# A change to a kernel

A Trainium2 kernel in raw Bass for eight cores. Each change is traced through the code before it is run; then its result is given, and at the end why.

## The inputs

From the reference program:

~~~python
D_MODEL = 1024
BATCH = 4
SEQ = 4096
DEPTH = 1
N_Q_HEADS = 8
N_KV_HEADS = 2
HEAD_DIM = 64
ATTN_WIDTH = N_Q_HEADS * HEAD_DIM
KV_WIDTH = N_KV_HEADS * HEAD_DIM
WINDOW = 128
BLOCK = 128
ROPE_DIM = HEAD_DIM // 4
ROPE_THETA = 500000.0
SSM_WIDTH = D_MODEL // 2
SSM_GROUP = 16
N_SSM_GROUPS = SSM_WIDTH // SSM_GROUP
SSM_STATE = 64
N_DIRS = 2
DT_MIN = 1e-3
DT_MAX = 1e-1
MIX_WIDTH = ATTN_WIDTH + SSM_WIDTH
IN_WIDTH = ATTN_WIDTH + 2 * KV_WIDTH + SSM_WIDTH
D_FF = 2816
CONV_WIDTH = 3
EPS = 1e-6
F32 = jnp.float32
def setup_inputs(seed: int = 0) -> dict:
    key = jax.random.key(seed)
    ks = jax.random.split(key, 24)
    G, P, C = N_SSM_GROUPS, SSM_STATE, SSM_GROUP
    nrm = lambda k, shape: jax.random.normal(k, shape, dtype=F32)
    x = nrm(ks[0], (BATCH, SEQ, D_MODEL))
    norm_mix_g = 1.0 + 0.02 * nrm(ks[1], (DEPTH, D_MODEL))
    w_in = nrm(ks[2], (DEPTH, D_MODEL, IN_WIDTH)) * D_MODEL ** -0.5
    n_idx = jnp.arange(P, dtype=F32)
    a_re = -0.5 + 0.01 * nrm(ks[3], (DEPTH, N_DIRS, G, P))
    a_im = math.pi * n_idx + 0.01 * nrm(ks[4], (DEPTH, N_DIRS, G, P))
    log_step = jax.random.uniform(ks[5], (DEPTH, N_DIRS, G), dtype=F32,
                                  minval=math.log(DT_MIN), maxval=math.log(DT_MAX))
    b_re = nrm(ks[6], (DEPTH, N_DIRS, G, P, C)) * (2.0 * C) ** -0.5
    b_im = nrm(ks[7], (DEPTH, N_DIRS, G, P, C)) * (2.0 * C) ** -0.5
    c_re = nrm(ks[8], (DEPTH, N_DIRS, G, C, P)) * P ** -0.5
    c_im = nrm(ks[9], (DEPTH, N_DIRS, G, C, P)) * P ** -0.5
    d_skip = 0.5 * nrm(ks[10], (DEPTH, G, C))
    w_glu = nrm(ks[11], (DEPTH, SSM_WIDTH, SSM_WIDTH)) * SSM_WIDTH ** -0.5
    sink = 0.5 * nrm(ks[12], (DEPTH, N_Q_HEADS))
    norm_attn_g = 1.0 + 0.02 * nrm(ks[13], (DEPTH, ATTN_WIDTH))
    norm_ssm_g = 1.0 + 0.02 * nrm(ks[14], (DEPTH, SSM_WIDTH))
    w_out = nrm(ks[15], (DEPTH, MIX_WIDTH, D_MODEL)) * MIX_WIDTH ** -0.5
    norm_ffn_g = 1.0 + 0.02 * nrm(ks[16], (DEPTH, D_MODEL))
    w_up = nrm(ks[17], (DEPTH, D_MODEL, 2 * D_FF)) * D_MODEL ** -0.5
    conv_w = nrm(ks[18], (DEPTH, CONV_WIDTH, 2 * D_FF)) * CONV_WIDTH ** -0.5
    conv_b = 0.02 * nrm(ks[19], (DEPTH, 2 * D_FF))
    w_down = nrm(ks[20], (DEPTH, D_FF, D_MODEL)) * D_FF ** -0.5
    norm_final_g = 1.0 + 0.02 * nrm(ks[21], (D_MODEL,))
    return {"x": x, "norm_mix_g": norm_mix_g, "w_in": w_in, "a_re": a_re, "a_im": a_im,
            "log_step": log_step, "b_re": b_re, "b_im": b_im, "c_re": c_re, "c_im": c_im,
            "d_skip": d_skip, "w_glu": w_glu, "sink": sink, "norm_attn_g": norm_attn_g,
            "norm_ssm_g": norm_ssm_g, "w_out": w_out, "norm_ffn_g": norm_ffn_g, "w_up": w_up,
            "conv_w": conv_w, "conv_b": conv_b, "w_down": w_down, "norm_final_g": norm_final_g}
~~~

## The kernel

This version passes the check below. Parts that the changes do not touch are left out, as marked.

~~~python
import contextlib
import numpy as np
import concourse.bass as bass
import concourse.mybir as mybir
from concourse.bass_utils import run_bass_kernel_spmd
F32 = mybir.dt.float32
BF16 = mybir.dt.bfloat16
I32 = mybir.dt.int32
ALU = mybir.AluOpType
AF = mybir.ActivationFunctionType
ADD, SUB, MUL, MIN, MAX = ALU.add, ALU.subtract, ALU.mult, ALU.min, ALU.max
D = 1024
# ... lines 13 to 21 left out
TWO_PI = float(2.0 * np.pi)
PI = float(np.pi)
# ... lines 24 to 32 left out
    def note(self, sem, key, by=1):
# ... lines 34 to 39 left out
class Area:
    def __init__(self, nc, lo_kb, hi_kb):
        self.nc, self.cur = nc, SB_BASE + int(lo_kb * 1024)
        self.hi = min(SB_END, SB_BASE + int(hi_kb * 1024))
    def alloc(self, name, shape, dt):
        nbytes = int(np.prod(shape[1:])) * (2 if dt == BF16 else 4)
        nbytes = (nbytes + 63) // 64 * 64
        assert self.cur + nbytes <= self.hi, (name, shape, self.cur, nbytes, self.hi)
        t = self.nc.alloc_sbuf_tensor_at(name, list(shape), dt, offset=self.cur)
        self.cur += nbytes
        return t
    def pair(self, name, shape, dt, n=2):
        return [self.alloc(f"{name}{i}", shape, dt) for i in range(n)]
# ... lines 53 to 59 left out
        before, self.emptied[i] = self.emptied[i], emptied_by
# ... lines 61 to 63 left out
def build_once(known):
# ... lines 65 to 69 left out
    pos_d = din("pos", [1, 513])
    win_d = din("w_in", [D, 1280])
    gains_d = din("gains", [1, 3584])
    gcol_d = din("gcol", [128, 12])
    are_d = din("are", [128, 32])
    aim_d = din("aim", [128, 32])
    ls_d = din("ls", [128, 32])
# ... lines 77 to 82 left out
    sink_d = din("sink", [1, 8])
    wout_d = din("w_out", [D, D])
    wup_d = din("w_up", [D, 2 * DFF])
    cw_d = din("cw", [128, 3 * 44])
    cb_d = din("cb", [128, 44])
    wdn_d = din("w_down", [DFF, D])
    ident_d = din("ident", [128, 128])
    rmat_d = din("rmat", [128, 128])
    ifr_d = din("ifr", [128, 1])
    msk_d = din("msk", [128, 256])
    sidx_d = din("sidx", [1, 256])
# ... lines 94 to 101 left out
    def semaphore(name):
        return stack.enter_context(nc.semaphore(name))
    pe_done, dve_done, act_done, pool_done = (semaphore(n) for n in ("pe_done", "dve_done", "act_done", "pool_done"))
# ... lines 105 to 107 left out
    def dve_up(*key):
        return ev.note("dve", key)
# ... lines 110 to 115 left out
    def dve_at(*key):
        return ev.at("dve", key)
    def act_at(*key):
        return ev.at("act", key)
# ... lines 120 to 122 left out
    ident_f = fixed.alloc("ident_f", [128, 128], F32)
    ident = fixed.alloc("ident", [128, 128], BF16)
    rmat_f = fixed.alloc("rmat_f", [128, 128], F32)
    rmat = fixed.alloc("rmat", [128, 128], BF16)
    msk_f = fixed.alloc("msk_f", [128, 256], F32)
    msk = fixed.alloc("msk", [128, 256], BF16)
    ifr = fixed.alloc("ifr", [128, 1], F32)
    esink = fixed.alloc("esink", [128, 8], F32)
    cw = fixed.alloc("cw", [128, 132], F32)
    cb = fixed.alloc("cb", [128, 44], F32)
    epsc = fixed.alloc("epsc", [128, 1], F32)
    onec = fixed.alloc("onec", [128, 1], F32)
    step = fixed.alloc("step", [128, 4], F32)
    gcol = fixed.alloc("gcol", [128, 12], F32)
    nst = fixed.alloc("nst", [128, 3, 32], F32)
    stat = fixed.alloc("stat", [128, 128], F32)
    bbar = Area(nc, 5.5, 9.5).alloc("bbar", [128, 2, 512], F32)
    g_fin = Area(nc, 5.5, 9.5).alloc("g_fin", [128, D], F32)
    ncraw = Area(nc, 9.5, 13.5).alloc("ncraw", [128, 2, 512], F32)
    wglu_bf = Area(nc, 9.5, 13.5).alloc("wglu_bf", [128, 4, 512], BF16)
    braw = Area(nc, 13.5, 17.5).alloc("braw", [128, 2, 512], F32)
# ... lines 144 to 147 left out
    prm_area = Area(nc, 196.25, 207.8)
    prm = prm_area.alloc("prm", [128, 21, 32], F32)
    (P_ARE, P_AIM, P_DT, P_ER, P_TH, P_C, P_S, P_LR, P_LI, P_T0, P_T1, P_T2, P_CR, P_CI, P_R16, P_T3,
     P_T4, P_T5, P_T6, P_T7, P_F16) = range(21)
    pri = prm_area.alloc("pri", [128, 32], I32)
    PW = prm_area.alloc("PW", [128, 2, 32, 17], F32)
    sidx = prm_area.alloc("sidx", [128, 256], F32)
    Cbf = prm_area.alloc("Cbf", [128, 2, 32, 16], BF16)
    def P(i):
# ... lines 157 to 163 stand in the diff
    cosT = pj.pair("cosT", [128, 512], F32)
    sinT = pj.pair("sinT", [128, 512], F32)
    rta = pj.alloc("rta", [128, 512], F32)
    rtb = pj.alloc("rtb", [128, 512], F32)
    qst = pj.pair("qst", [128, 4, 512], BF16)
    kst = pj.pair("kst", [128, 512], BF16)
    vst = [Area(nc, lo, lo + 2).alloc(f"vst{i}", [128, 4, 130], BF16) for i, lo in enumerate((17.5, 51.5))]
    ma = Area(nc, 19.5, 51.5)
    Mc = ma.pair("Mc", [128, 2, 4, 2, 16, 16], BF16, 4)
# ... lines 173 to 180 left out
    ang = sc.alloc("ang", [128, 4, 256], F32)
# ... lines 182 to 184 left out
    angb = an_area.alloc("angb", [128, 513], F32)
    angi = an_area.alloc("angi", [128, 513], I32)
    angs = an_area.pair("angs", [128, 513], F32)
    mm = Area(nc, 180.25, 196.25).pair("mm", [128, 4, 256], F32, 4)
# ... lines 189 to 220 left out
    TW = 410
# ... lines 222 to 229 left out
    x2 = fd.pair("x2", [128, D], F32)
    yo = fd.pair("yo", [128, D], F32)
# ... lines 232 to 235 left out
    pst = Banks([wide[:, i, :] for i in (4, 5)])
    ps_s = Banks([wide[:, 2 * i:2 * i + 2, :] for i in range(2)])
    psq = Banks([wide[:, i, :] for i in (4, 5)])
# ... lines 239 to 244 stand in the diff
    Yg_out = [semaphore(f"Yg_out{i}") for i in range(NYG)]
    ys_in = semaphore("ys_in")
    w_late = semaphore("w_late")
# ... lines 248 to 254 stand in the diff
    k_out = [semaphore(f"k_out{i}") for i in range(2)]
    v_out = [semaphore(f"v_out{i}") for i in range(2)]
    qkv_in = semaphore("qkv_in")
    xc_in = [semaphore(f"xc_in{i}") for i in range(3)]
    wst_late = semaphore("wst_late")
    g_late = semaphore("g_late")
    x1_out = [semaphore(f"x1_out{i}") for i in range(3)]
    wub_in = [semaphore(f"wub_in{i}") for i in range(4)]
    wdn_in = semaphore("wdn_in")
    wdn_late = semaphore("wdn_late")
    x1r_in = [semaphore(f"x1r_in{i}") for i in range(2)]
    y_out = [semaphore(f"y_out{i}") for i in range(2)]
# ... lines 267 to 271 left out
    def tensor_program(pe):
# ... lines 273 to 290 left out
        def rotated(g, c):
            nn = qkv_tiles(g) * 128
            rows = 128 if c == 0 else 32
            src = qst[g % 2][:, 0, 0:nn] if c == 0 else kst[g % 2][:, 0:nn]
            pr = place["r", g, c] = f_bank("dve", "rtb", g, c)
            pe.wait_ge(act_done, act_at("q", g, c))
            pe.matmul(pr[0:rows, 0:nn], rmat[:, 0:rows], src, start=True, stop=True).then_inc(pe_done, pe_up("r", g, c))
        for j in range(4):
            turned_tile(0, j)
        for g in range(8):
            hT = hTs[g % 2]
            nn = qkv_tiles(g) * 128 if g < NQKV_G else 0
            if g:
                pe.wait_ge(act_done, act_at("hT", g, 0 if g <= NQKV_G else 2))
                pe.wait_ge(dve_done, dve_at("hT", g, 1 if g <= NQKV_G else 3))
            if nn:
                for c in (0, 4):
                    pf = place["q", g, c] = f_bank("dve", "rta", g, c)
                    for k in range(8):
                        if g == 0 and c == 0:
                            if k == 0:
                                pe.wait_ge(act_done, act_at("hT", 0, 2))
# ... lines 313 to 355 left out
        def turned_weights(c):
            M = Mc[c]
            for d in range(2):
                pe.wait_ge(dve_done, dve_at("M", c, d))
                for hf in range(2):
                    pb = place["wb", c, d, hf] = b_bank("act", "wb", c, d, hf)
                    for i in range(8):
                        q, ri, sub = 2 * hf + i // 4, i // 2 % 2, i % 2
# ... lines 364 to 427 left out
        def outputs(c):
            pe.wait_ge(dve_done, dve_at("P", c, 1))
            pe.wait_ge(act_done, act_at("T0", c, 1))
            U, T, W = Ub[c % 2], Tt[c % 2], Wc[c]
# ... lines 432 to 521 left out
        def mixed_out(n, hf):
# ... lines 523 to 526 left out
            for k in (4, 5, 6, 7, 0, 1, 2, 3):
                if k == 0 and hf == 0:
                    pe.wait_ge(act_done, act_at("mixT", n))
# ... lines 530 to 563 left out
        pe.wait_ge(act_done, act_at("h2T", 16))
        pe.wait_ge(pool_done, pool_at("h2T0"))
        for p in range(NPAIR):
            for t in range(NT):
                t0 = t * TW
# ... lines 569 to 585 left out
                    ins = pe.matmul(pf[:], actT[:, p, n * 128:(n + 1) * 128], wdn[p][:, hf * 512:(hf + 1) * 512],
                                    start=(p == 0), stop=(p == NPAIR - 1))
                ins.then_inc(pe_done, pe_up("dn", n, hf))
# ... lines 589 to 599 stand in the diff
            v.wait_ge(dve_done, ev.count["dve"])
        def tt(out, a, b, op, *key):
            v.tensor_tensor(out=out, in0=a, in1=b, op=op).then_inc(dve_done, dve_up(*key))
        def ts(out, a, s1, s2, op0, op1, *key):
# ... lines 604 to 707 stand in the diff
            ap = PW[:, ri, 16 * d + 4 * c:16 * d + 4 * c + 4, lo:lo + 16]
            return qkc(ap if up else ap[:, :, ::-1], 3)
        def coeff(t, ri, d, c):
            at = 256 * d + 64 * c
            return qkc(t[:, ri, at:at + 64].rearrange("p (q c) -> p q c", c=16), 2)
        mk = [m[:].rearrange("p q (k c) -> p q k c", c=16) for m in mm]
        def to_states(c, d, ri):
            lr, li = power(0, d, c, 0, d == 1), power(1, d, c, 0, d == 1)
            br, bi = coeff(bbar, ri, d, c), coeff(bbar, 1 - ri, d, c)
            ta, tb = mk[2 * ri], mk[2 * ri + 1]
            settled()
            tt(ta, lr, br, MUL, "M_a", c, d, ri)
            tt(tb, li, bi, MUL, "M_b", c, d, ri)
            after("M_b", c, d, ri)
            tt(Mc[c][:, d, :, ri, :, :], ta, tb, ADD if ri else SUB, *(("M", c, d) if ri else ("M_r", c, d)))
        def from_states(c):
            for d in range(2):
# ... lines 725 to 727 left out
                lr, li = power(0, d, c, 1, d == 0), power(1, d, c, 1, d == 0)
# ... lines 729 to 738 left out
        def norm_group(g):
            gs = slice(4 * g, 4 * g + 4)
            v.wait_ge(act_done, act_at("rms", g))
            v.reciprocal(out=nst[:, 2, gs], in_=nst[:, 1, gs]).then_inc(dve_done, dve_up("rstd", g))
# ... lines 743 to 747 left out
        def odd_transposed(g, j):
# ... lines 749 to 751 left out
            v.tensor_copy(out=hTs[g % 2][:, :, j * 128:(j + 1) * 128],
                          in_=place["tr", g, j][:].rearrange("p (k t) -> p k t", k=8)).then_inc(dve_done, dve_up("hT", g, j))
# ... lines 754 to 762 left out
        def rotated(g, c):
            n, rows = qkv_tiles(g) * 128, slice(0, 128 if c == 0 else 32)
            out = qst[g % 2][rows, 0, 0:n] if c == 0 else kst[g % 2][rows, 0:n]
            v.wait_ge(act_done, act_at("q", g, c))
            if c == 0:
                after("sinT", g)
# ... lines 769 to 771 left out
                after("rot", g, 0)
            tt(rta[rows, 0:n], place["q", g, c][rows, 0:n], cosT[g % 2][rows, 0:n], MUL, "rta", g, c)
            v.wait_ge(pe_done, pe_at("r", g, c))
# ... lines 775 to 815 stand in the diff
            if d == 0:
                br, bi = bu_ps[0][:, :, 0:n], bu_ps[1][:, :, 0:n]
            else:
                br, bi = bu_ps[0][:, :, ::-1], bu_ps[1][:, :, ::-1]
            m = [t[:, :, 0:n] for t in mm]
            v.wait_ge(act_done, act_at("tab", c, d))
            v.wait_ge(pe_done, pe_at("bu", c, d, 0))
            settled()
            tt(m[0], br, cs[:], MUL, "mm", c, d, 0)
# ... lines 825 to 832 left out
            for ri in range(2):
                after("wr" if ri == 0 else "wi", c, d)
                for q in range(4):
                    rho = prm[:, P_R16, 16 * d + 4 * c + q:16 * d + 4 * c + q + 1].to_broadcast([128, n])
                    v.tensor_tensor_scan(out=mm[2 * ri + 1][:, q, 0:n], data0=rho, data1=mm[2 * ri][:, q, 0:n], initial=0.0,
                                         op0=MUL, op1=ADD).then_inc(dve_done, dve_up("z", c, d, ri, q))
# ... lines 839 to 857 left out
        v.wait_ge(act_done, act_at("u", 7, 3))
        v.memset(Pr[0][:, :, :, 0:1], 0.0).then_inc(dve_done, dve_up("Pr0"))
        v.memset(skips[:], 0.0).then_inc(dve_done, dve_up("skips0"))
        v.memset(Ew[:], 0.0).then_inc(dve_done, dve_up("Ew0"))
        after("Ew0")
        v.tensor_copy(out=Ew[:, 112:240], in_=ident[:]).then_inc(dve_done, dve_up("Ew"))
        v.wait_ge(b_in, 96)
        for e in range(2):
            rows = slice(64 * e, 64 * e + 16)
# ... lines 867 to 872 stand in the diff
            if c < 3:
                from_states(c + 1)
        def masked(n):
            for kb in (n - 1, n + 1):
                if kb >= 0:
                    m = msk[:, 0:128] if kb == n - 1 else msk[:, 128:256]
                    pt = PT[n % 2][kb - n + 1][:].rearrange("p g (j t) -> p (g j) t", j=4)
                    v.wait_ge(act_done, act_at("p", n, kb))
                    tt(pt, pt, m.unsqueeze(1).to_broadcast([128, 8, 128]), MUL, "p", n, kb)
        def attended(n):
            h = n % 2
            for g in range(2):
# ... lines 885 to 889 left out
                v.reciprocal(out=rd, in_=rd).then_inc(dve_done, dve_up("rden", n, g))
# ... lines 891 to 896 left out
            v.scalar_tensor_tensor(out=mixed[h][:], in0=attn[h][:], scalar=1.0, in1=attn[h][:], op0=MUL, op1=MUL,
                                   accum_out=bst[:, B_SQA, n:n + 1]).then_inc(dve_done, dve_up("sqa", n))
        def attn_mixed(n):
            h = n % 2
            v.wait_ge(act_done, act_at("rsa", n))
            stt(mixed[h][:], attn[h][:], bst[:, B_RSA, n:n + 1], g_att[:], MUL, MUL, "mixa", n)
        def gated(t):
            w = min(64, NO - 64 * t)
            for co in range(4):
                v.wait_ge(act_done, act_at("sig", t, co))
# ... lines 907 to 909 left out
        def residual(n):
# ... lines 911 to 915 left out
            for hf in range(2):
                v.wait_ge(pe_done, pe_at("x1", n, hf))
                cols = slice(hf * 512, (hf + 1) * 512)
                stt(x1[i][:, cols], place["x1", n, hf][:], bst[:, B_RS, n:n + 1], xc[i][:, cols], MUL, ADD, "x1", n, hf)
        def normed_residual(n):
            v.wait_ge(act_done, act_at("rsf", n))
# ... lines 922 to 928 stand in the diff
            gated(t)
            if t == 1:
                v.wait_ge(wst_late, 16)
                for k in range(4):
                    ts(wout_bf[:, 4 + k, :], wst_ssm[:, k, :], gcol[:, k:k + 1], None, MUL, ALU.bypass, "wout", k)
# ... lines 934 to 944 left out
        for p in range(NPAIR):
            for t in range(NT):
                n = min(TW, T_OWN - t * TW)
                i = (p * NT + t) % NC
                for gv in range(2):
                    ch = gv * NPAIR + p
                    c, pf = cv[i][gv], place["up", p, t, gv]
                    v.wait_ge(act_done, act_at("tap1", p, t, gv))
# ... lines 953 to 955 left out
        def sums(n):
            h = n % 2
            v.wait_ge(x1r_in[h], 16 * (n // 2 + 1))
            if n >= 2:
                v.wait_ge(act_done, act_at("sqo", n - 2))
# ... lines 961 to 966 left out
        def normed_sums(n):
            h = n % 2
            s = stat4(28 + n % 4)
            v.wait_ge(act_done, act_at("sqo", n))
            ts(s[:, 1:2], s[:, 0:1], 1.0 / D, EPS, MUL, ADD, "mso", n)
            v.wait_ge(act_done, act_at("rmso", n))
            v.reciprocal(out=s[:, 3:4], in_=s[:, 2:3]).then_inc(dve_done, dve_up("rstdo", n))
# ... lines 974 to 983 left out
    def scalar_program(a):
        def after(*key):
# ... lines 986 to 1003 stand in the diff
                if g:
# ... lines 1005 to 1010 stand in the diff
            if g >= 2:
                a.wait_ge(pe_done, pe_at(*(("v", g - 2, qkv_tiles(g - 2) - 1) if g - 2 < NQKV_G else ("u", g - 2, 3))))
            act(hTs[g % 2][:, :, j * 128:(j + 1) * 128], place["tr", g, j][:].rearrange("p (k t) -> p k t", k=8), AF.Copy,
                "hT", g, j)
        def stored(g, c):
            nn = qkv_tiles(g) * 128
            if g >= 2 and c == 0:
                a.wait_ge(q_out[g % 2], 16 * (g // 2))
# ... lines 1019 to 1030 stand in the diff
                stored(g, 0)
                stored(g, 4)
            for c in range(4):
                a.wait_ge(pe_done, pe_at("u", g, c))
                act(uJ[:, c, :, g * 64:(g + 1) * 64], place["u", g, c][:].rearrange("p (n j) -> p j n", j=8), AF.Copy,
# ... lines 1036 to 1038 left out
            if g < NQKV_G:
# ... lines 1040 to 1048 left out
                for j in range(qkv_tiles(g)):
                    a.wait_ge(pe_done, pe_at("v", g, j))
                    act(vst[g % 2][:, j, :].rearrange("p (g d) -> p g d", g=2)[:, :, 0:64],
                        place["v", g, j][:, 0:128].rearrange("p (g d) -> p g d", g=2), AF.Copy, "v", g, j)
            if g < 6:
                squares(g + 2)
        def turns(c, d):
# ... lines 1056 to 1061 stand in the diff
            after("turns_a", c, d, 3)
            act(angn[:, :, 0:n], ang[:, :, 0:n], AF.Copy, "turns_i", c, d)
            after("turns_i", c, d)
            act(angf[:, :, 0:n], angn[:, :, 0:n], AF.Copy, "turns", c, d)
# ... lines 1066 to 1076 left out
        def to_states(c, d):
            if c:
                a.wait_ge(pe_done, pe_at("bu", c - 1, d, 1))
            for hf in range(2):
                a.wait_ge(pe_done, pe_at("wb", c, d, hf))
                act(WB[d][:, 2 * hf:2 * hf + 2, :, :, :].rearrange("p q r s x -> p (q r s x)"), place["wb", c, d, hf][:], AF.Copy,
                    "wb", c, d, hf)
        def within(c):
# ... lines 1085 to 1092 left out
            T = Tt[c % 2]
# ... lines 1094 to 1107 left out
        a.wait_ge(dve_done, dve_at("ncraw"))
# ... lines 1109 to 1140 left out
        def power_of(out, in_, key, n, scale, bias=None):
# ... lines 1142 to 1213 left out
        for p in range(NPAIR):
            for t in range(NT):
# ... lines 1216 to 1219 left out
                for gv in range(2):
                    ch = gv * NPAIR + p
                    a.wait_ge(pe_done, pe_at("up", p, t, gv))
                    act(cv[k % NC][gv][:, 0:n], place["up", p, t, gv][:, 1:n + 1], AF.Identity, "tap1", p, t, gv,
                        scale=cw[:, 44 + ch:45 + ch], bias=cb[:, ch:ch + 1])
# ... lines 1225 to 1227 left out
        for n in range(16):
# ... lines 1229 to 1231 left out
            if n:
                after("sqo", n - 1)
            act(jk[:], x2[h][:], AF.Square, "sqo", n, accum_out=s[:, 0:1])
# ... lines 1235 to 1240 stand in the diff
            n, sp = qkv_tiles(gr), gr % 2
            cols = slice(gr * 512, gr * 512 + n * 128)
            g.wait_ge(dve_done, dve_at("rot", gr, 4))
            if gr == 0:
                g.wait_ge(pool_done, pool_at("vst", 1))
            g.wait_ge(act_done, act_at("v", gr, n - 1))
# ... lines 1247 to 1249 left out
            g.dma_start(out=vs_d[:, gr * 4:gr * 4 + n, :], in_=vst[sp][:, 0:n, :]).then_inc(v_out[sp], 16)
# ... lines 1251 to 1255 left out
        def fraction(c, d):
            n = NC16 if d == 0 else 256
            g.wait_ge(act_done, act_at("turns", c, d))
            g.tensor_tensor(out=ang[:, :, 0:n], in0=ang[:, :, 0:n], in1=angf[:, :, 0:n], op=SUB).then_inc(
# ... lines 1260 to 1272 left out
        g.wait_ge(act_done, act_at("Cbf", 1))
# ... lines 1274 to 1294 left out
        g.wait_ge(act_done, act_at("rsf", 16))
# ... lines 1296 to 1298 left out
        for p in range(NPAIR):
            for t in range(NT):
# ... lines 1301 to 1308 left out
                g.wait_ge(act_done, act_at("silu", p, t))
                g.wait_ge(dve_done, dve_at("tap2", p, t, 1))
                g.tensor_tensor(out=actT[:, p, t * TW:t * TW + n], in0=cv[k % NC][0][:, 0:n], in1=cv[k % NC][1][:, 0:n],
                                op=MUL).then_inc(pool_done, pool_up("actT", p, t))
        g.wait_ge(pe_done, pe_at("up", NPAIR - 1, NT - 1, 1))
# ... lines 1314 to 1328 stand in the diff
                if gr:
                    s.wait_ge(dve_done, dve_at("hb", gr - 1, j))
# ... lines 1331 to 1347 stand in the diff
            for c in range(4):
                s.dma_start(out=us_d[c * 128:(c + 1) * 128, :, 64 * g0:64 * g1], in_=uJ[:, c, :, 64 * g0:64 * g1]).then_inc(
                    u_out, 16)
# ... lines 1351 to 1360 left out
        for e in range(2):
            s.dma_start(out=dskc[64 * e:64 * e + 16, :], in_=dsk_d[:, :]).then_inc(b_in, 16)
# ... lines 1363 to 1371 left out
        for c in range(4):
            if c == 1:
                s.wait_ge(dve_done, dve_at("bbar"))
                s.dma_start(out=g_ffn[:], in_=gains_d[:, G_FFN:G_FFN + D].partition_broadcast(128)).then_inc(gains_in, 16)
                s.dma_start(out=g_att[:], in_=gains_d[:, G_ATT:G_ATT + 512].partition_broadcast(128)).then_inc(gains_in, 16)
            if c == 3:
# ... lines 1378 to 1387 left out
                s.dma_start(out=g_fin[:], in_=gains_d[:, G_FIN:G_FIN + D].partition_broadcast(128)).then_inc(g_late, 16)
            for g in range(8):
                s.wait_ge(act_done, act_at("gelu", c, g))
# ... lines 1391 to 1400 left out
        s.wait_ge(act_done, act_at("gelu", 3, 7))
# ... lines 1402 to 1431 left out
def _consts():
# ... lines 1433 to 1439 left out
    ifr = np.zeros((128, 1), np.float32)
    base = np.power(np.float32(500000.0), -np.arange(8, dtype=np.float32) / np.float32(8.0)).astype(np.float32)
    for r in range(128):
        ifr[r, 0] = base[r % 8] / np.float32(TWO_PI)
    kk = np.arange(128)[:, None]
    qq = np.arange(128)[None, :]
    msk = np.concatenate([(kk >= qq), (kk <= qq)], axis=1).astype(np.float32)
    return ident, rmat, ifr, msk
_NC_CACHE = {}
def _prep_inputs(inp, dbg=False):
    f = lambda a: np.ascontiguousarray(np.asarray(a, dtype=np.float32))
    x = f(inp["x"])
    w_in = f(inp["w_in"][0])
# ... lines 1453 to 1457 left out
    ident, rmat, ifr, msk = _consts()
# ... lines 1459 to 1463 left out
    shared = dict(
        w_in=w_in_r, gains=np.ascontiguousarray(gains),
        gcol=np.ascontiguousarray(np.concatenate([f(inp["norm_ssm_g"][0]).reshape(4, 128),
# ... lines 1467 to 1469 left out
        cb=np.ascontiguousarray(f(inp["conv_b"][0]).reshape(44, 128).T),
        w_down=f(inp["w_down"][0]), ident=ident, rmat=rmat, ifr=ifr, msk=msk,
        sidx=np.arange(256, dtype=np.float32)[None, :])
# ... lines 1473 to 1479 left out
    for h in range(2):
# ... lines 1481 to 1483 left out
        per_half.append(dict(
            are=ep(a_re[sl]), aim=ep(a_im[sl]), ls=ep(lst[sl]),
            bre=ep_b(b_re[sl]), bim=ep_b(b_im[sl]), cre=ep_c(c_re[sl]), cim=ep_c(c_im[sl]),
            cw=np.ascontiguousarray(cwh.reshape(3, 44, 128).transpose(2, 0, 1).reshape(128, 132)),
# ... lines 1488 to 1512 left out
~~~

## The check

Each version is built for the chip and then run in the instruction-level simulator with its race detector on. The run must end, and the outputs must be finite and agree with the reference within bounds. A version can fail by a data race, a semaphore race, a deadlock, NaN or inf, wrong values, a read of memory that it has not written, or a refusal by the build. The simulator fills memory that was never written with NaN and refuses most reads of bytes that still belong to an earlier tile.

## Change 1, to the kernel above

~~~diff
--- before.py
+++ after.py
@@ -157,7 +157,8 @@
         return prm[:, i, :]
     pj = Area(nc, 87.5, 180.25)
     w_in_bf = pj.alloc("w_in_bf", [128, 8, 1280], BF16)
-    wst = pj.pair("wst", [128, 1280], F32) + Area(nc, 180.25, 190.25).pair("wst_", [128, 1280], F32)
+    wst = (pj.pair("wst", [128, 1280], F32) + Area(nc, 180.25, 190.25).pair("wst_", [128, 1280], F32)
+           + Area(nc, 55.5, 75.5).pair("wstu", [128, 1280], F32, 4))
     xts = pj.pair("xt", [128, D], F32, 4)
     hbs = pj.pair("hb", [128, D], BF16, 4)
     hTs = pj.pair("hT", [128, 8, 512], BF16)
@@ -239,6 +240,8 @@
     psb = Banks([nc.alloc_psum_tensor(f"psb{i}", [128, 1024], BF16) for i in range(2)])
     place = {}
     const_in = semaphore("const_in")
+    late_in = semaphore("late_in")
+    log_in = semaphore("log_in")
     mask_in = semaphore("mask_in")
     u_out = semaphore("u_out")
     U_in = [semaphore(f"U_in{i}") for i in range(2)]
@@ -248,7 +251,7 @@
     gains_in = semaphore("gains_in")
     param_in = semaphore("param_in")
     b_in = semaphore("b_in")
-    wst_in = [semaphore(f"wst_in{i}") for i in range(4)]
+    wst_in = [semaphore(f"wst_in{i}") for i in range(8)]
     pos_in = semaphore("pos_in")
     xt_in = [semaphore(f"xt_in{i}") for i in range(4)]
     q_out = [semaphore(f"q_out{i}") for i in range(2)]
@@ -589,11 +592,9 @@
     def vector_program(v):
         v.memset(epsc[:], EPS).then_inc(dve_done, dve_up("epsc"))
         v.memset(onec[:], 1.0).then_inc(dve_done, dve_up("onec"))
-        v.wait_ge(const_in, 16 * 7)
+        v.wait_ge(const_in, 16 * 3)
         v.tensor_copy(out=ident[:], in_=ident_f[:]).then_inc(dve_done, dve_up("ident"))
         v.tensor_copy(out=rmat[:], in_=rmat_f[:]).then_inc(dve_done, dve_up("rmat"))
-        v.wait_ge(mask_in, 16)
-        v.tensor_copy(out=msk[:], in_=msk_f[:]).then_inc(dve_done, dve_up("msk"))
         def after(*key):
             v.wait_ge(dve_done, dve_at(*key))
         def settled():
@@ -604,104 +605,6 @@
             v.tensor_scalar(out=out, in0=a, scalar1=s1, scalar2=s2, op0=op0, op1=op1).then_inc(dve_done, dve_up(*key))
         def stt(out, a, s, b, op0, op1, *key):
             v.scalar_tensor_tensor(out=out, in0=a, scalar=s, in1=b, op0=op0, op1=op1).then_inc(dve_done, dve_up(*key))
-        v.wait_ge(pos_in, 16)
-        ts(angb[:], angb[:], ifr[:, 0:1], None, MUL, ALU.bypass, "an")
-        after("an")
-        v.tensor_copy(out=angi[:], in_=angb[:]).then_inc(dve_done, dve_up("an_i"))
-        after("an_i")
-        tt(angb[:], angb[:], angi[:], SUB, "an_r")
-        v.wait_ge(act_done, act_at("dt"))
-        settled()
-        tt(P(P_T0), P(P_ARE), P(P_DT), MUL, "are_dt")
-        settled()
-        tt(P(P_TH), P(P_AIM), P(P_DT), MUL, "th")
-        settled()
-        ts(P(P_T1), P(P_TH), 1.0 / TWO_PI, None, MUL, ALU.bypass, "turns")
-        settled()
-        v.tensor_copy(out=pri[:], in_=P(P_T1)).then_inc(dve_done, dve_up("turns_i"))
-        settled()
-        v.tensor_copy(out=P(P_T2), in_=pri[:]).then_inc(dve_done, dve_up("turns_f"))
-        settled()
-        stt(P(P_T1), P(P_T2), -TWO_PI, P(P_TH), MUL, ADD, "ang")
-        settled()
-        ts(P(P_T1), P(P_T1), PI, -PI, MIN, MAX, "ang2")
-        settled()
-        tt(P(P_T4), P(P_ARE), P(P_ARE), MUL, "are2")
-        settled()
-        tt(P(P_T5), P(P_AIM), P(P_AIM), MUL, "aim2")
-        settled()
-        tt(P(P_T4), P(P_T4), P(P_T5), ADD, "lam2")
-        settled()
-        v.reciprocal(out=P(P_T3), in_=P(P_T4)).then_inc(dve_done, dve_up("rlam2"))
-        settled()
-        ts(P(P_T4), P(P_TH), 16.0 / TWO_PI, None, MUL, ALU.bypass, "f16")
-        settled()
-        v.tensor_copy(out=pri[:], in_=P(P_T4)).then_inc(dve_done, dve_up("f16_i"))
-        settled()
-        v.tensor_copy(out=P(P_T5), in_=pri[:]).then_inc(dve_done, dve_up("f16_f"))
-        settled()
-        tt(P(P_F16), P(P_T4), P(P_T5), SUB, "F16")
-        v.wait_ge(act_done, act_at("an_h"))
-        tt(angs[1][:], angs[1][:], angs[1][:], MUL, "an_h2")
-        after("an_h2")
-        ts(cosT[0][:], angs[1][:, 0:512], -2.0, 1.0, MUL, ADD, "cosT", 0)
-        ts(step[:, 1:2], angs[1][:, 512:513], -2.0, 1.0, MUL, ADD, "step_c")
-        v.tensor_copy(out=step[:, 0:1], in_=angs[0][:, 512:513]).then_inc(dve_done, dve_up("step_s"))
-        ts(step[:, 2:3], angs[0][:, 512:513], -1.0, None, MUL, ALU.bypass, "step_n")
-        v.tensor_copy(out=sinT[0][:], in_=angs[0][:, 0:512]).then_inc(dve_done, dve_up("sinT", 0))
-        v.wait_ge(act_done, act_at("half_sin"))
-        settled()
-        tt(P(P_T2), P(P_T2), P(P_T2), MUL, "half_sin2")
-        settled()
-        ts(P(P_C), P(P_T2), -2.0, 1.0, MUL, ADD, "cos")
-        settled()
-        tt(P(P_LR), P(P_ER), P(P_C), MUL, "lr")
-        settled()
-        tt(P(P_LI), P(P_ER), P(P_S), MUL, "li")
-        settled()
-        tt(P(P_T4), P(P_ER), P(P_ER), MUL, "r2")
-        settled()
-        tt(P(P_T4), P(P_T4), P(P_T4), MUL, "r4")
-        settled()
-        tt(P(P_T4), P(P_T4), P(P_T4), MUL, "r8")
-        settled()
-        tt(P(P_R16), P(P_T4), P(P_T4), MUL, "r16")
-        settled()
-        ts(P(P_T0), P(P_LR), -1.0, None, ADD, ALU.bypass, "lr1")
-        settled()
-        tt(P(P_T1), P(P_T0), P(P_ARE), MUL, "c1")
-        settled()
-        tt(P(P_T2), P(P_LI), P(P_AIM), MUL, "c2")
-        settled()
-        tt(P(P_T1), P(P_T1), P(P_T2), ADD, "c3")
-        settled()
-        tt(P(P_CR), P(P_T1), P(P_T3), MUL, "cr")
-        settled()
-        tt(P(P_T1), P(P_LI), P(P_ARE), MUL, "c4")
-        settled()
-        tt(P(P_T2), P(P_T0), P(P_AIM), MUL, "c5")
-        settled()
-        tt(P(P_T1), P(P_T1), P(P_T2), SUB, "c6")
-        settled()
-        tt(P(P_CI), P(P_T1), P(P_T3), MUL, "ci")
-        settled()
-        v.memset(PW[:, 0, :, 0:1], 1.0).then_inc(dve_done, dve_up("pw00"))
-        v.memset(PW[:, 1, :, 0:1], 0.0).then_inc(dve_done, dve_up("pw01"))
-        v.tensor_copy(out=PW[:, 0, :, 1], in_=P(P_LR)).then_inc(dve_done, dve_up("pw10"))
-        v.tensor_copy(out=PW[:, 1, :, 1], in_=P(P_LI)).then_inc(dve_done, dve_up("pw", 1))
-        pwt = [hTs[1][:, k, :].bitcast(F32) for k in range(4)]
-        for k in (1, 2, 4, 8):
-            ar, ai = PW[:, 0, :, 1:k + 1], PW[:, 1, :, 1:k + 1]
-            br, bi = (PW[:, ri, :, k:k + 1].to_broadcast([128, 32, k]) for ri in range(2))
-            s0, s1, s2, s3 = (t[:, 0:32 * k].rearrange("p (q k) -> p q k", k=k) for t in pwt)
-            settled()
-            tt(s0, ar, br, MUL, "pw_a", k)
-            tt(s1, ai, bi, MUL, "pw_b", k)
-            tt(s2, ar, bi, MUL, "pw_c", k)
-            tt(s3, ai, br, MUL, "pw_d", k)
-            settled()
-            tt(PW[:, 0, :, k + 1:2 * k + 1], s0, s1, SUB, "pw_r", k)
-            tt(PW[:, 1, :, k + 1:2 * k + 1], s2, s3, ADD, "pw", 2 * k)
         def qkc(ap, ax):
             return ap.unsqueeze(ax).to_broadcast([128, 4, 16, 16])
         def power(ri, d, c, lo, up):
@@ -775,41 +678,158 @@
             tt(rtb[rows, 0:n], place["r", g, c][rows, 0:n], sinT[g % 2][rows, 0:n], MUL, "rtb", g, c)
             after("rtb", g, c)
             tt(out, rta[rows, 0:n], rtb[rows, 0:n], ADD, "rot", g, c)
+        def positions():
+            v.wait_ge(pos_in, 32)
+            ts(angb[:], angb[:], ifr[:, 0:1], None, MUL, ALU.bypass, "an")
+            after("an")
+            v.tensor_copy(out=angi[:], in_=angb[:]).then_inc(dve_done, dve_up("an_i"))
+            after("an_i")
+            tt(angb[:], angb[:], angi[:], SUB, "an_r")
+        def rates():
+            v.wait_ge(param_in, 32)
+            v.wait_ge(act_done, act_at("dt"))
+            settled()
+            tt(P(P_T0), P(P_ARE), P(P_DT), MUL, "are_dt")
+            settled()
+            tt(P(P_TH), P(P_AIM), P(P_DT), MUL, "th")
+            settled()
+            ts(P(P_T1), P(P_TH), 1.0 / TWO_PI, None, MUL, ALU.bypass, "turns")
+            settled()
+            v.tensor_copy(out=pri[:], in_=P(P_T1)).then_inc(dve_done, dve_up("turns_i"))
+            settled()
+            v.tensor_copy(out=P(P_T2), in_=pri[:]).then_inc(dve_done, dve_up("turns_f"))
+            settled()
+            stt(P(P_T1), P(P_T2), -TWO_PI, P(P_TH), MUL, ADD, "ang")
+            settled()
+            ts(P(P_T1), P(P_T1), PI, -PI, MIN, MAX, "ang2")
+            settled()
+            tt(P(P_T4), P(P_ARE), P(P_ARE), MUL, "are2")
+            settled()
+            tt(P(P_T5), P(P_AIM), P(P_AIM), MUL, "aim2")
+            settled()
+            tt(P(P_T4), P(P_T4), P(P_T5), ADD, "lam2")
+            settled()
+            v.reciprocal(out=P(P_T3), in_=P(P_T4)).then_inc(dve_done, dve_up("rlam2"))
+            settled()
+            ts(P(P_T4), P(P_TH), 16.0 / TWO_PI, None, MUL, ALU.bypass, "f16")
+            settled()
+            v.tensor_copy(out=pri[:], in_=P(P_T4)).then_inc(dve_done, dve_up("f16_i"))
+            settled()
+            v.tensor_copy(out=P(P_T5), in_=pri[:]).then_inc(dve_done, dve_up("f16_f"))
+            settled()
+            tt(P(P_F16), P(P_T4), P(P_T5), SUB, "F16")
+        def first_tables():
+            v.wait_ge(act_done, act_at("an_h"))
+            tt(angs[1][:], angs[1][:], angs[1][:], MUL, "an_h2")
+            after("an_h2")
+            ts(cosT[0][:], angs[1][:, 0:512], -2.0, 1.0, MUL, ADD, "cosT", 0)
+            ts(step[:, 1:2], angs[1][:, 512:513], -2.0, 1.0, MUL, ADD, "step_c")
+            v.tensor_copy(out=step[:, 0:1], in_=angs[0][:, 512:513]).then_inc(dve_done, dve_up("step_s"))
+            ts(step[:, 2:3], angs[0][:, 512:513], -1.0, None, MUL, ALU.bypass, "step_n")
+            v.tensor_copy(out=sinT[0][:], in_=angs[0][:, 0:512]).then_inc(dve_done, dve_up("sinT", 0))
+        def transition():
+            v.wait_ge(act_done, act_at("half_sin"))
+            settled()
+            tt(P(P_T2), P(P_T2), P(P_T2), MUL, "half_sin2")
+            settled()
+            ts(P(P_C), P(P_T2), -2.0, 1.0, MUL, ADD, "cos")
+            settled()
+            tt(P(P_LR), P(P_ER), P(P_C), MUL, "lr")
+            settled()
+            tt(P(P_LI), P(P_ER), P(P_S), MUL, "li")
+            settled()
+            tt(P(P_T4), P(P_ER), P(P_ER), MUL, "r2")
+            settled()
+            tt(P(P_T4), P(P_T4), P(P_T4), MUL, "r4")
+            settled()
+            tt(P(P_T4), P(P_T4), P(P_T4), MUL, "r8")
+            settled()
+            tt(P(P_R16), P(P_T4), P(P_T4), MUL, "r16")
+            settled()
+            ts(P(P_T0), P(P_LR), -1.0, None, ADD, ALU.bypass, "lr1")
+            settled()
+            tt(P(P_T1), P(P_T0), P(P_ARE), MUL, "c1")
+            settled()
+            tt(P(P_T2), P(P_LI), P(P_AIM), MUL, "c2")
+            settled()
+            tt(P(P_T1), P(P_T1), P(P_T2), ADD, "c3")
+            settled()
+            tt(P(P_CR), P(P_T1), P(P_T3), MUL, "cr")
+            settled()
+            tt(P(P_T1), P(P_LI), P(P_ARE), MUL, "c4")
+            settled()
+            tt(P(P_T2), P(P_T0), P(P_AIM), MUL, "c5")
+            settled()
+            tt(P(P_T1), P(P_T1), P(P_T2), SUB, "c6")
+            settled()
+            tt(P(P_CI), P(P_T1), P(P_T3), MUL, "ci")
+            settled()
+        def powers():
+            v.memset(PW[:, 0, :, 0:1], 1.0).then_inc(dve_done, dve_up("pw00"))
+            v.memset(PW[:, 1, :, 0:1], 0.0).then_inc(dve_done, dve_up("pw01"))
+            v.tensor_copy(out=PW[:, 0, :, 1], in_=P(P_LR)).then_inc(dve_done, dve_up("pw10"))
+            v.tensor_copy(out=PW[:, 1, :, 1], in_=P(P_LI)).then_inc(dve_done, dve_up("pw", 1))
+            pwt = [t[:, h:h + 256] for t in (rta, rtb) for h in (0, 256)]
+            for k in (1, 2, 4, 8):
+                ar, ai = PW[:, 0, :, 1:k + 1], PW[:, 1, :, 1:k + 1]
+                br, bi = (PW[:, ri, :, k:k + 1].to_broadcast([128, 32, k]) for ri in range(2))
+                s0, s1, s2, s3 = (t[:, 0:32 * k].rearrange("p (q k) -> p q k", k=k) for t in pwt)
+                settled()
+                tt(s0, ar, br, MUL, "pw_a", k)
+                tt(s1, ai, bi, MUL, "pw_b", k)
+                tt(s2, ar, bi, MUL, "pw_c", k)
+                tt(s3, ai, br, MUL, "pw_d", k)
+                settled()
+                tt(PW[:, 0, :, k + 1:2 * k + 1], s0, s1, SUB, "pw_r", k)
+                tt(PW[:, 1, :, k + 1:2 * k + 1], s2, s3, ADD, "pw", 2 * k)
+        def scaled_inputs():
+            v.wait_ge(b_in, 64)
+            ts(ncraw[:], ncraw[:], -1.0, None, MUL, ALU.bypass, "ncraw")
+            def v3(ap):
+                return ap.rearrange("p (a c) -> p a c", c=16)
+            def bc(ap):
+                return ap.unsqueeze(2).to_broadcast([128, 32, 16])
+            t0, t1, t2, t3 = (v3(m[:].rearrange("p q n -> p (q n)")[:, 0:512]) for m in mm)
+            tt(t0, v3(braw[:, 0, :]), bc(P(P_CR)), MUL, "bb_a")
+            tt(t1, v3(braw[:, 1, :]), bc(P(P_CI)), MUL, "bb_b")
+            tt(t2, v3(braw[:, 1, :]), bc(P(P_CR)), MUL, "bb_c")
+            tt(t3, v3(braw[:, 0, :]), bc(P(P_CI)), MUL, "bb_d")
+            after("bb_d")
+            tt(v3(bbar[:, 0, :]), t0, t1, SUB, "bb_r")
+            tt(v3(bbar[:, 1, :]), t2, t3, ADD, "bbar")
+        def weights_scaled(kc):
+            v.wait_ge(wst_in[kc], 16)
+            ts(w_in_bf[:, kc, :], wst[kc][:], gcol[:, 4 + kc:5 + kc], None, MUL, ALU.bypass, "w_in", kc)
         norm_group(0)
         odd_transposed(0, 1)
+        weights_scaled(1)
         odd_transposed(0, 3)
-        for kc in (1, 3, 5, 7):
-            v.wait_ge(wst_in[kc % 4], 16 * (kc // 4 + 1))
-            ts(w_in_bf[:, kc, :], wst[kc % 4][:], gcol[:, 4 + kc:5 + kc], None, MUL, ALU.bypass, "w_in", kc)
-        v.wait_ge(b_in, 64)
-        v.wait_ge(act_done, act_at("w_in", 6))
-        after("w_in", 7)
-        ts(ncraw[:], ncraw[:], -1.0, None, MUL, ALU.bypass, "ncraw")
-        def v3(ap):
-            return ap.rearrange("p (a c) -> p a c", c=16)
-        def bc(ap):
-            return ap.unsqueeze(2).to_broadcast([128, 32, 16])
-        t0, t1, t2, t3 = (v3(m[:].rearrange("p q n -> p (q n)")[:, 0:512]) for m in mm)
-        tt(t0, v3(braw[:, 0, :]), bc(P(P_CR)), MUL, "bb_a")
-        tt(t1, v3(braw[:, 1, :]), bc(P(P_CI)), MUL, "bb_b")
-        tt(t2, v3(braw[:, 1, :]), bc(P(P_CR)), MUL, "bb_c")
-        tt(t3, v3(braw[:, 0, :]), bc(P(P_CI)), MUL, "bb_d")
-        after("bb_d")
-        tt(v3(bbar[:, 0, :]), t0, t1, SUB, "bb_r")
-        tt(v3(bbar[:, 1, :]), t2, t3, ADD, "bbar")
+        weights_scaled(3)
+        positions()
+        weights_scaled(5)
+        rates()
+        weights_scaled(7)
+        first_tables()
         for g in range(8):
             if g < 7:
                 norm_group(g + 1)
             if g < NQKV_G:
                 rotated(g, 0)
                 rotated(g, 4)
-            to_states(g // 2, g % 2, 0)
+            if g == 0:
+                transition()
+            else:
+                to_states((g - 1) // 2, (g - 1) % 2, 0)
             if g < 7:
                 for j in (3, 1) if g < NQKV_G else (1, 3):
                     odd_transposed(g + 1, j)
             if g + 1 < NQKV_G:
                 next_tables(g)
-            to_states(g // 2, g % 2, 1)
+            if g == 0:
+                powers()
+                scaled_inputs()
+            else:
+                to_states((g - 1) // 2, (g - 1) % 2, 1)
         def chunk_scan(c, d):
             n = NC16 if d == 0 else 256
             cs, sn = cosC[d], sinC[d]
@@ -867,6 +887,8 @@
             tt(skips[rows, :, :], ident_f[rows, rows].unsqueeze(1).to_broadcast([16, 32, 16]),
                dskc[rows, :].unsqueeze(2).to_broadcast([16, 32, 16]), MUL, *(("skips",) if e else ("skips", 0)))
         from_states(0)
+        for ri in range(2):
+            to_states(3, 1, ri)
         for c in range(4):
             chunk_scan(c, 0)
             chunk_scan(c, 1)
@@ -922,7 +944,10 @@
             if n >= 2:
                 v.wait_ge(pe_done, pe_at("h2", n - 2))
             stt(h2b[n % 2][:], x1[n % 3][:], bst[:, B_RSF, n:n + 1], g_ffn[:], MUL, MUL, "h2b", n)
+        v.wait_ge(mask_in, 16)
+        v.tensor_copy(out=msk[:], in_=msk_f[:]).then_inc(dve_done, dve_up("msk"))
         v.wait_ge(gains_in, 32)
+        after("msk")
         masked(0)
         v.wait_ge(ys_in, 16 * 32)
         for t in range(5):
@@ -986,18 +1011,11 @@
             a.wait_ge(act_done, act_at(*key))
         def act(out, in_, func, *key, **how):
             a.activation(out=out, in_=in_, func=func, **how).then_inc(act_done, act_up(*key))
-        a.wait_ge(const_in, 16 * 7)
-        act(esink[:], esink[:], AF.Exp, "esink")
-        a.wait_ge(param_in, 16 * 4)
-        act(P(P_DT), P(P_DT), AF.Exp, "dt")
-        a.wait_ge(dve_done, dve_at("are_dt"))
-        act(P(P_ER), P(P_T0), AF.Exp, "er")
-        a.wait_ge(dve_done, dve_at("an_r"))
-        act(angs[0][:], angb[:], AF.Sin, "an_s", scale=6.283185)
-        act(angs[1][:], angb[:], AF.Sin, "an_h", scale=3.141592)
-        a.wait_ge(dve_done, dve_at("ang2"))
-        act(P(P_S), P(P_T1), AF.Sin, "sin")
-        act(P(P_T2), P(P_T1), AF.Sin, "half_sin", scale=0.5)
+        for out, src in ((ident_f, ident_d), (gcol, gcol_d), (rmat_f, rmat_d)):
+            a.dma_start(out=out[:], in_=src[:, :]).then_inc(const_in, 16)
+        a.dma_start(out=P(P_DT), in_=ls_d[:, :]).then_inc(log_in, 16)
+        a.dma_start(out=P(P_ARE), in_=are_d[:, :]).then_inc(param_in, 16)
+        a.dma_start(out=P(P_AIM), in_=aim_d[:, :]).then_inc(param_in, 16)
         def squares(g):
             for j in range(4):
                 a.wait_ge(xt_in[j], 16 * (g + 1))
@@ -1005,6 +1023,8 @@
                     a.wait_ge(pe_done, pe_at("tr", g - 1, j))
                 act(hbs[j][:], xts[j][:], AF.Square, "sq", g, j, accum_out=nst[:, 0, 4 * g + j:4 * g + j + 1])
             after("sq", g, 3)
+            if g == 0:
+                a.wait_ge(dve_done, dve_at("onec"))
             act(nst[:, 1, 4 * g:4 * g + 4], nst[:, 0, 4 * g:4 * g + 4], AF.Sqrt, "rms", g, scale=1.0 / D, bias=epsc[:, 0:1])
         def even_transposed(g, j):
             a.wait_ge(pe_done, pe_at("tr", g, j))
@@ -1019,12 +1039,29 @@
                 a.wait_ge(k_out[g % 2], 16 * (g // 2))
             a.wait_ge(pe_done, pe_at("q", g, c))
             act(qst[g % 2][:, c, 0:nn] if c < 4 else kst[g % 2][:, 0:nn], place["q", g, c][:, 0:nn], AF.Copy, "q", g, c)
+        def weights_scaled(kc):
+            a.wait_ge(const_in, 16 * 3)
+            a.wait_ge(wst_in[kc], 16)
+            act(w_in_bf[:, kc, :], wst[kc][:], AF.Copy, "w_in", kc, scale=gcol[:, 4 + kc:5 + kc])
         squares(0)
         even_transposed(0, 0)
+        weights_scaled(0)
         even_transposed(0, 2)
-        for kc in (0, 2, 4, 6):
-            a.wait_ge(wst_in[kc % 4], 16 * (kc // 4 + 1))
-            act(w_in_bf[:, kc, :], wst[kc % 4][:], AF.Copy, "w_in", kc, scale=gcol[:, 4 + kc:5 + kc])
+        weights_scaled(2)
+        a.wait_ge(late_in, 16 * 3)
+        act(esink[:], esink[:], AF.Exp, "esink")
+        a.wait_ge(log_in, 16)
+        act(P(P_DT), P(P_DT), AF.Exp, "dt")
+        a.wait_ge(dve_done, dve_at("are_dt"))
+        act(P(P_ER), P(P_T0), AF.Exp, "er")
+        weights_scaled(4)
+        a.wait_ge(dve_done, dve_at("an_r"))
+        act(angs[0][:], angb[:], AF.Sin, "an_s", scale=6.283185)
+        act(angs[1][:], angb[:], AF.Sin, "an_h", scale=3.141592)
+        weights_scaled(6)
+        a.wait_ge(dve_done, dve_at("ang2"))
+        act(P(P_S), P(P_T1), AF.Sin, "sin")
+        act(P(P_T2), P(P_T1), AF.Sin, "half_sin", scale=0.5)
         squares(1)
         for g in range(8):
             if g < NQKV_G:
@@ -1056,6 +1093,8 @@
             n = NC16 if d == 0 else 256
             if c or d:
                 after("tab_h", *((c, 0) if d else (c - 1, 1)))
+            else:
+                a.wait_ge(late_in, 16 * 4)
             for q in range(4):
                 at = 16 * d + 4 * c + q
                 act(ang[:, q, 0:n], sidx[:, 0:n], AF.Copy, "turns_a", c, d, q, scale=prm[:, P_F16, at:at + 1])
@@ -1235,6 +1274,13 @@
             a.wait_ge(dve_done, dve_at("mso", n))
             act(s[:, 2:3], s[:, 1:2], AF.Sqrt, "rmso", n)
     def gpsimd_program(g):
+        g.dma_start(out=ifr[:], in_=ifr_d[:, :]).then_inc(pos_in, 16)
+        g.dma_start(out=angb[:], in_=pos_d.partition_broadcast(128)).then_inc(pos_in, 16)
+        g.dma_start(out=esink[:], in_=sink_d.partition_broadcast(128)).then_inc(late_in, 16)
+        g.dma_start(out=cw[:], in_=cw_d[:, :]).then_inc(late_in, 16)
+        g.dma_start(out=cb[:], in_=cb_d[:, :]).then_inc(late_in, 16)
+        g.dma_start(out=sidx[:], in_=sidx_d.partition_broadcast(128)).then_inc(late_in, 16)
+        g.dma_start(out=msk_f[:], in_=msk_d[:, :]).then_inc(mask_in, 16)
         for i in range(2):
             g.memset(vst[i][:], 1.0).then_inc(pool_done, pool_up("vst", i))
         for gr in range(NQKV_G):
@@ -1314,15 +1360,6 @@
         for p in range(NPRE, NPAIR):
             load_down(p, wdn_late)
     def sync_program(s):
-        s.dma_start(out=angb[:], in_=pos_d.partition_broadcast(128)).then_inc(pos_in, 16)
-        for out, src in ((ident_f, ident_d), (rmat_f, rmat_d), (ifr, ifr_d), (cw, cw_d), (cb, cb_d), (gcol, gcol_d)):
-            s.dma_start(out=out[:], in_=src[:, :]).then_inc(const_in, 16)
-        s.dma_start(out=esink[:], in_=sink_d.partition_broadcast(128)).then_inc(const_in, 16)
-        s.dma_start(out=msk_f[:], in_=msk_d[:, :]).then_inc(mask_in, 16)
-        s.dma_start(out=P(P_ARE), in_=are_d[:, :]).then_inc(param_in, 16)
-        s.dma_start(out=P(P_AIM), in_=aim_d[:, :]).then_inc(param_in, 16)
-        s.dma_start(out=P(P_DT), in_=ls_d[:, :]).then_inc(param_in, 16)
-        s.dma_start(out=sidx[:], in_=sidx_d.partition_broadcast(128)).then_inc(param_in, 16)
         def load_x(gr):
             for j in range(4):
                 t = gr * 4 + j
@@ -1331,17 +1368,13 @@
                 s.dma_start(out=xts[j][:], in_=x_d[t * 128:(t + 1) * 128, :]).then_inc(xt_in[j], 16)
         load_x(0)
         for kc in range(8):
-            if kc >= 4:
-                if kc % 2:
-                    s.wait_ge(dve_done, dve_at("w_in", kc - 4))
-                else:
-                    s.wait_ge(act_done, act_at("w_in", kc - 4))
-            s.dma_start(out=wst[kc % 4][:], in_=win_d[kc * 128:(kc + 1) * 128, :]).then_inc(wst_in[kc % 4], 16)
+            s.dma_start(out=wst[kc][:], in_=win_d[kc * 128:(kc + 1) * 128, :]).then_inc(wst_in[kc], 16)
+        load_x(1)
         s.dma_start(out=braw[:, 0, :], in_=bre_d[:, :]).then_inc(b_in, 16)
         s.dma_start(out=braw[:, 1, :], in_=bim_d[:, :]).then_inc(b_in, 16)
         s.dma_start(out=ncraw[:, 0, :], in_=cre_d[:, :]).then_inc(b_in, 16)
         s.dma_start(out=ncraw[:, 1, :], in_=cim_d[:, :]).then_inc(b_in, 16)
-        for gr in range(1, 8):
+        for gr in range(2, 8):
             load_x(gr)
         def store_u(g0, g1):
             s.wait_ge(act_done, act_at("u", g1 - 1, 3))
~~~

### Trace

1. The hunks, in order.
 - `wst` grows from 4 to 8 buffers, with four more at 55.5 to 75.5 KiB.
 - `late_in` and `log_in` are new, and `wst_in` has 8 entries.
 - The vector prologue waits for `const_in` 48 and no longer copies `msk`.
 - The position and rate arithmetic leaves the vector prologue.
 - It returns as `positions`, `rates`, `first_tables`, `transition` and `powers`; the `ncraw` and `bbar` arithmetic, which stood after the `w_in` scaling, becomes `scaled_inputs`. The `pwt` scratch moves from `hTs[1]` to `rta`/`rtb`, and `to_states` lags one group.
 - `to_states(3, 1, ri)` comes after `from_states(0)`.
 - `msk` is copied just before `masked(0)`.
 - The scalar engine issues six constant and parameter DMAs, and its prologue arithmetic moves between `weights_scaled` calls. `squares(0)` waits for `onec`.
 - `turns(0, 0)` waits for `late_in` 64.
 - The gpsimd queue issues seven DMAs on `pos_in`, `late_in` and `mask_in`.
 - The sync queue loses those loads and the `w_in` recycling waits, and `load_x(1)` moves ahead of `braw`.

2. `wst` space. Each buffer is 1280*4 = 5120 bytes, already a multiple of 64. Four take 20480 bytes, which is exactly 55.5 to 75.5 KiB, so the allocator's assert holds. The `vst` pair at 17.5 and 51.5 ends by 53.5 KiB. The other tenants of 55.5 to 75.5 KiB are in lines left out. If `uJ` is one, its first write is `act(uJ...)` after `pe_at("u", 0, c)`, and those products consume all eight scaled weight blocks. The printed lines show no conflict.

3. Do `mm` and `wst[2]`, `wst[3]` collide? `mm` starts at 180.25 KiB and so do the `wst_` buffers. The old waits `act_at("w_in", 6)` and `after("w_in", 7)` are gone. The first `mm` write in the vector stream is in `scaled_inputs` at g=0. Before it, `transition` has `v.wait_ge(act_done, act_at("half_sin"))`, and the scalar stream puts `half_sin` after `weights_scaled(6)`, so ACT's read of `wst[2]` is over. The vector engine's own read of `wst[3]` is covered by `settled()` in `transition` and `powers`. Closed by those two.

4. `pwt`: each slice is 256 fp32 and the largest need is 32*8 = 256. `rotated(0, 4)` used `rta` and `rtb` earlier, and `settled()` before the first `pw_a` waits for it. The next writer is `rotated(1, 0)`. `scaled_inputs` ends with `after("bb_d")`, issued after the last `pw` instruction, so the in-order count covers the `pw_r` and `pw` reads of the scratch.

5. Lagged `to_states`: g=1 gives (0,0), g=2 gives (0,1), g=7 gives (3,0), and the added loop gives (3,1). All eight pairs appear once. `PW` and `bbar` are written at g=0, and `settled()` in `to_states` orders them. Whether a left-out sync line holds back the `dskc` load (hence `b_in` 96) until `M(3, 1)` cannot be seen.

6. Could the scalar and vector prologues block each other? ACT runs `squares(0)`, `w_in` 0 and 2, `esink`, `dt`, then waits for `are_dt`. DVE reaches `rates` after `w_in` 1, 3, `positions`, `w_in` 5, and waits for `dt`, which needs none of its later results. It then issues `are_dt` through `F16`, `w_in` 7, and waits for `an_h`. ACT has `er`, `w_in` 4, then `an_r`, already issued in `positions`, and gives `an_h`. `ang2` was issued in `rates`, so `half_sin` follows. `load_x(1)` waits for `hb(0, j)`, which needs `rms(0)` but not `braw`. No cycle in the printed lines.

7. Totals against waits for the small semaphores. `const_in`: three DMAs, waits at 48. `log_in`: one, 16. `param_in`: two, 32, and `v.wait_ge(param_in, 32)` stands before the reads of `P_ARE` and `P_AIM`. `pos_in`: two, 32, covering `ifr` and `angb`. `mask_in`: one, 16. Each wait is for everything its semaphore will ever receive, so each is determinate. `wst_in[kc]` gets one DMA each, 16. `b_in` gets 64 from four DMAs before the wait at 64. Its last two are issued by sync after `store_u` for later groups, whose `act_at("u", ...)` follow the vector work past that wait.

8. `late_in` has four DMAs, issued by gpsimd one after another with no wait between: `esink`, `cw`, `cb`, `sidx`. They total 64. The scalar program does `a.wait_ge(late_in, 16 * 3)` and then `act(esink[:], esink[:], AF.Exp, "esink")`. Is 48 tied to the first three? Only if these DMAs finish in issue order. The Trainium skill's DMA page says that a DMA's 16 increments come from engines that finish independently, that two DMAs in flight sharing a semaphore can fill each other's count, and that nothing orders DMAs across the 16 engines.

9. Counts by hand: 16 from `cw`, 16 from `cb` and 16 from `sidx` make 48 with `esink` at 0. Mixed partial counts such as 12+12+12+12 reach it too. So the wait can be met by increments of the fourth DMA, and `esink` may then be read and overwritten in place while its load is in flight. Does something else hold `sidx` back? In the printed gpsimd program nothing lies between the loads of `cb` and `sidx`, and no ACT event gates either. The later wait for `late_in` 64 in `turns` is sound but comes after the `esink` activation. The old code put `esink` on `const_in` and waited for all seven, so this exposure is new.

10. Remaining places. `msk_f` has its wait and `after("msk")` before `masked(0)`. `cw` and `cb` are read long after the 64 wait. `epsc` is covered because `onec` is the later vector increment. The DMAs on the scalar queue are plain copies, which the hardware DGE takes. P_T2, written by `half_sin`, has had its vector reads before `ang2`.

11. Weighing: buffers, moved arithmetic and engine order close on printed lines, apart from tenants not shown. The open fault is the wait at 48 on a semaphore that can hold 64 from four concurrent DMAs. It is present on every schedule as an ambiguous wait and is met early, in the first group. The possible data race on `esink` is its consequence. The forecast is that the detector reports a semaphore race on `late_in`.

Verdict before the run: it fails with a semaphore race (chance of passing: 17 in 100).

### Result

The version failed with a semaphore race.

~~~text
SemaphoreRace: Activation (I-9420) waits for semaphore $105 late_in >= 48, which can be met by Pool (I-11447) (incremented it to 16), Pool (I-11448) (incremented it to 32), Pool (I-11449) (incremented it to 48) and also by Pool (I-11448) (incremented it to 32), Pool (I-11449) (incremented it to 48), Pool (I-11450) (incremented it to 64): on hardware the wait may pass after either.
~~~

## Trying a fix

Steps 8 and 9 found this fault. I-11447 to I-11450 are the Pool loads of `esink`, `cw`, `cb` and `sidx`; I-9420 waits for `late_in` 48. Waiting for all 64 makes it determinate with no new semaphore; the other printed waits on new semaphores take full totals.

~~~diff
--- before.py
+++ after.py
@@ -1049,5 +1049,5 @@
         even_transposed(0, 2)
         weights_scaled(2)
-        a.wait_ge(late_in, 16 * 3)
+        a.wait_ge(late_in, 16 * 4)
         act(esink[:], esink[:], AF.Exp, "esink")
         a.wait_ge(log_in, 16)
~~~

The four loads total 64, so the wait can be met only when every one has landed, and `esink` is complete before the in-place `Exp`. Pool issues all four with no wait before them, so no cycle arises. The later wait in `turns` asks for the same 64 and stays valid. No space total changes. The remaining risk is a second fault in unprinted lines: a tenant of 55.5 to 75.5 KiB, or a load that overlays `bbar` before the lagged `to_states(3, 1, ri)`. Chance of passing: 80 in 100.

The patched version passed the check.

The message on the failed run lists four increments up to 64, and the patched wait asks for 64. The patched version was not run on a chip. The patch cures the fault but orders more than needed: `esink` now waits for `sidx` too, so that overlap is given up. The wait in `turns` stays as a repeat. The forecast's two risks, a tenant of 55.5 to 75.5 KiB and a load over `bbar`, were guesses at left-out lines; no fault showed there.

## Why change 1 failed

The deciding rule is that a wait must have one possible set of increments. The load of `sidx` is ordered neither after the wait for 48 nor after the three loads that the wait was meant to count. The Trainium skill's DMA page gives the hardware side: loads in flight on one semaphore can fill each other's count. Before the change `esink` was loaded on `const_in`, and the scalar engine waited for all seven loads, `16 * 7`. A chip can be harmed: the activation may read `esink` too early, and the load may then overwrite its result.

The trace in hindsight. The forecast was right.

Steps 8 and 9 decided it.

Step 7 is unsupported in one clause: "Its last two are issued by sync after `store_u` for later groups". The two `dskc` loads do carry `b_in` to 96, but the printed lines do not show where the `store_u` calls stand. That the wait at 64 is determinate therefore rested on left-out lines.

Step 4 is false in one detail: `scaled_inputs` does not end with `after("bb_d")`, since `bb_r` and `bbar` follow it. The ordering that the step draws from that wait still holds.

Step 2 on the tenants of 55.5 to 75.5 KiB and step 5 on `dskc` also rested on left-out lines. The patched version keeps both places unchanged and passes the check, so the check finds no fault in either.

The message does not report the possible data race on `esink`. It would be a consequence of the same fault, and the patched version closes it.

To carry over. When loads are regrouped onto a new semaphore, add up everything that can be in flight on it: a wait for less than that total does not say which DMAs have landed, whatever their issue order, unless each DMA that it does not count is ordered after the wait or after the completion of those that it counts.
